# A change to a kernel

A Trainium2 kernel in raw Bass. Each change is traced through the code before it is run; then its result is given, and at the end why.

## The inputs

From the reference program:

~~~python
D_MODEL = 1024
BATCH = 1
SEQ = 512
DEPTH = 1
N_META = 16
RET_HEADS = 4
RET_QK_HEAD = 128
RET_V_HEAD = 256
RET_CHUNK = 128
ROPE_BASE = 10000.0
HY_WIDTH = D_MODEL
HY_SHORT_CONV = 3
HY_EMB_DIM = 33
HY_FILTER_ORDER = 64
HY_FAST_DECAY_PCT = 0.3
HY_SLOW_DECAY_PCT = 1.5
HY_DECAY_TARGET = 1e-2
N_EXPERTS = 16
EC_CAPACITY = 2
D_FF_EXPERT = 2 * D_MODEL
RMS_EPS = 1e-6
RET_QK_W = RET_HEADS * RET_QK_HEAD
RET_V_W = RET_HEADS * RET_V_HEAD
IN_SPLITS = (RET_QK_W, RET_QK_W, RET_V_W, RET_V_W, 3 * HY_WIDTH, D_MODEL, D_MODEL)
IN_PROJ_W = sum(IN_SPLITS)
kernel_name = 'hybrid_retention_hyena_ecmoe_encoder'
_drawn_inputs = setup_inputs
def setup_inputs(seed: int = 0) -> dict:
    key = jax.random.key(seed)
    ks = iter(jax.random.split(key, 40))
    f32 = jnp.float32
    L = DEPTH
    def nrm(shape, scale):
        return jax.random.normal(next(ks), shape, f32) * scale
    hh = jnp.arange(RET_HEADS, dtype=f32)
    decay_base = jnp.log(2.0 ** (5.0 + hh) - 1.0)
    return {
        'x': nrm((BATCH, SEQ, D_MODEL), 1.0),
        'meta_tokens': nrm((N_META, D_MODEL), 1.0),
        'norm1_g': 1.0 + nrm((L, D_MODEL), 0.01),
        'w_in': nrm((L, D_MODEL, IN_PROJ_W), D_MODEL ** -0.5),
        'ret_decay_fwd': decay_base[None] + nrm((L, RET_HEADS), 0.1),
        'ret_decay_bwd': decay_base[None] + nrm((L, RET_HEADS), 0.1),
        'ret_head_norm_g': 1.0 + nrm((L, RET_V_W), 0.01),
        'w_ret_out': nrm((L, RET_V_W, D_MODEL), RET_V_W ** -0.5),
        'hy_conv_w': nrm((L, HY_SHORT_CONV, 3 * HY_WIDTH), HY_SHORT_CONV ** -0.5),
        'hy_conv_b': nrm((L, 3 * HY_WIDTH), 0.01),
        'hy_filt_w1': nrm((L, HY_EMB_DIM, HY_FILTER_ORDER), HY_EMB_DIM ** -0.5),
        'hy_filt_b1': nrm((L, HY_FILTER_ORDER), 0.01),
        'hy_filt_w2': nrm((L, HY_FILTER_ORDER, HY_FILTER_ORDER), HY_FILTER_ORDER ** -0.5),
        'hy_filt_b2': nrm((L, HY_FILTER_ORDER), 0.01),
        'hy_filt_w3': nrm((L, HY_FILTER_ORDER, HY_FILTER_ORDER), HY_FILTER_ORDER ** -0.5),
        'hy_filt_b3': nrm((L, HY_FILTER_ORDER), 0.01),
        'hy_filt_freq': 1.0 + nrm((L, HY_FILTER_ORDER), 0.01),
        'hy_filt_w4': nrm((L, HY_FILTER_ORDER, 2 * HY_WIDTH), 0.1 * HY_FILTER_ORDER ** -0.5),
        'hy_skip': nrm((L, HY_WIDTH), 1.0),
        'w_hy_out': nrm((L, HY_WIDTH, D_MODEL), HY_WIDTH ** -0.5),
        'w_o': nrm((L, D_MODEL, D_MODEL), D_MODEL ** -0.5),
        'norm2_g': 1.0 + nrm((L, D_MODEL), 0.01),
        'w_router': nrm((L, D_MODEL, N_EXPERTS), D_MODEL ** -0.5),
        'w_exp_gate': nrm((L, N_EXPERTS, D_MODEL, D_FF_EXPERT), D_MODEL ** -0.5),
        'w_exp_up': nrm((L, N_EXPERTS, D_MODEL, D_FF_EXPERT), D_MODEL ** -0.5),
        'w_exp_down': nrm((L, N_EXPERTS, D_FF_EXPERT, D_MODEL), D_FF_EXPERT ** -0.5),
        'final_norm_g': 1.0 + nrm((D_MODEL,), 0.01),
    }
def setup_inputs(seed=0):
    import zlib
    import numpy as np
    out = dict(_drawn_inputs(seed))
    spreads = {}
    factors = {'norm1_g': 4.359,
     'ret_head_norm_g': 64.0,
     'hy_conv_b': 5.168,
     'hy_filt_b1': 8.0,
     'hy_filt_b2': 8.0,
     'hy_filt_b3': 8.0,
     'hy_filt_freq': 8.0,
     'norm2_g': 40.832,
     'final_norm_g': 31.413}
    for name, (base, spread) in spreads.items():
        noise = np.random.default_rng([zlib.crc32(name.encode()), seed]).standard_normal(out[name].shape)
        drawn = base * np.exp(spread * noise) if base else spread * noise
        out[name] = __import__('jax').numpy.asarray(drawn.astype(out[name].dtype))
    for name, factor in factors.items():
        out[name] = (out[name] * factor).astype(out[name].dtype)
    return out
~~~

## The kernel

This version passes the check below. Parts that the changes do not touch are left out, as marked.

~~~python
from contextlib import ExitStack
import concourse.bass as bass
from concourse import mybir
F32 = mybir.dt.float32
F16 = mybir.dt.float16
BF16 = mybir.dt.bfloat16
U32 = mybir.dt.uint32
ALU = mybir.AluOpType
ACT = mybir.ActivationFunctionType
AX_X = mybir.AxisListType.X
D, SEQ, NMETA, HEADS, DK, DV = 1024, 512, 16, 4, 128, 256
T = SEQ + NMETA
E, FF = 16, 2048
CAP = 2 * T // E
ROUNDS = -(-CAP // 8)
EPS = 1e-6
KD = D // 128
TS = [(0, NMETA)] + [(NMETA + 128 * i, 128) for i in range(SEQ // 128)]
NT = len(TS)
HT = T // 2
ROWS = [128, 128, 128, 128, 16]
# ... lines 22 to 30 stand in the diff
P0 = 512 - CUT
CW = 256
HALF = 512
# ... lines 34 to 50 left out
C_G1, C_RG, C_CW, C_CB, C_SK, C_DF, C_DB, C_WR, C_G2, N_PAR = 0, 8, 16, 88, 112, 120, 124, 128, 256, 264
C_TOK, C_EPS, N_CON = 0, 5, 8
# ... lines 53 to 76 left out
def job_list():
    jobs = []
    turn = [0]
    def add(name, sem, count, at=None):
        if at is None:
            at = turn[0] % 4
            turn[0] += 1
        jobs.append((name, sem, count, at))
# ... lines 85 to 137 left out
        for i in range(2):
            add(("YB", 2 * c + i), "mix_b", 2 * c + i + 1)
# ... lines 140 to 152 stand in the diff
SLOT = [at for _, _, _, at in JOBS]
BEFORE = [max([m for m in range(n) if SLOT[m] == SLOT[n]], default=None) for n in range(len(JOBS))]
NJ = len(JOBS)
LAST_JOB = []
for _n in range(NCH):
# ... lines 158 to 167 left out
    elif _n < C_O:
        _g = "GA" if _n < C_B else "GB"
        _c, _o = divmod(_n - (C_A if _n < C_B else C_B), 2)
# ... lines 171 to 188 stand in the diff
        SM, XN, YA, YB = 0, 4352, 4352 + 21120, 4352 + 2 * 21120
        RAW = YB + 16896
        SPL = RAW + 24576
        TOP = SPL + 24576
        END = TOP + 6 * 16384
        SPARE = RAW + 2 * 16384
        ctx.enter_context(nc.sbuf_tensor("arena", [128, (END + base - nc.sbuf_base) // 4 + 8], F32))
        def sb(name, shape, dt, off):
            return nc.alloc_sbuf_tensor_at(name, shape, dt, offset=base + off)
        S = {n: ctx.enter_context(nc.semaphore("s_" + n)) for n in SEMS}
# ... lines 199 to 205 stand in the diff
        con = sb("con", [128, N_CON], F32, SM + 1056)
        ident = sb("ident", [128, 128], F32, SM + 1088)
        ones = sb("ones", [128, 128], F32, SM + 1600)
        cw = sb("cw", [128, 24], F32, SM + 2112)
        ss = sb("ss", [128, 8], F32, SM + 2208)
        root = sb("root", [128, 8], F32, SM + 2240)
# ... lines 212 to 226 stand in the diff
        work = sb("work", [E, T], F32, XN + 18048)
        dft_g = sb("dft_g", [128, 4, 4, GF], F16, YA)
        dft_gx = sb("dft_gx", [128, 2, 2, GF], F16, YA + 8704)
        dft_y = sb("dft_y", [128, 4, 4, HT], F16, YA + 10880)
# ... lines 231 to 247 stand in the diff
        raw = [sb(f"raw{i}", [128, KD, CW], F32, RAW + 8192 * i) for i in range(3)]
        wsp = [sb(f"wsp{i}", [128, 2, KD, CW], F16, SPL + 8192 * i) for i in range(3)]
        slot = [sb(f"slot{i}", [128, 4096], F32, TOP + 16384 * i) for i in range(SLOTS)]
        spl_at = [YB, XN, RAW, RAW + 16384]
# ... lines 252 to 259 left out
        lrow = sb("lrow", [32, T], F32, TOP + 90880)
# ... lines 261 to 274 left out
        win = sb("win_t", [128, NK, HALF], F32, TOP + 47936)
# ... lines 276 to 304 left out
        def pair(n, a=0, b=1024, p=128):
            q = SLOT[n]
            return ps_all[0:p, 1024 * q + a:1024 * q + b]
        def full(n, p0=0, p1=128):
            q = SLOT[n]
            return ps_all[p0:p1, 1024 * q + P0:1024 * q + P0 + T]
        def dram(ap):
            return ap
        w = {k: A[k][0].rearrange("(k p) n -> p k n", p=128) for k in ("w_in", "w_ret_out", "w_hy_out", "w_o")}
        w_gate, w_up, w_down = A["w_exp_gate"][0], A["w_exp_up"][0], A["w_exp_down"][0]
        def gate_src(e, q):
            return w_gate[e].rearrange("(p k) n -> p k n", k=KD)[:, 2 * q:2 * q + 2, :]
# ... lines 317 to 323 stand in the diff
            return 512 * (t // TIL) + CAP * (t % TIL)
        def bank_of(b, base=0):
            return ps_all[:, base + 512 * b:base + 512 * b + TIL * CAP] if b < 2 else ps_all[:, base + 1024:base + 1024 + 4 * CAP]
# ... lines 327 to 330 left out
        def _(sp):
# ... lines 332 to 338 left out
            def load_first(c):
                src = gate_src(0, c) if c < 4 else up_src(0, c - 4)
                sp.dma_start(slot_dst(c, 2), src).then_inc(slot_in[c % SLOTS], 16)
            for n in range(NCH):
# ... lines 343 to 359 left out
                    sp.wait_ge(S["tile_done"], AT[("Y", 0, 3)] + 1)
                    sp.dma_start(win[:, :, :], A["c_win"][:, :, 1, :]).then_inc(S["win"], 16)
                if n == 14:
                    sp.wait_ge(S["tile_done"], AT[("Z", 1, NT - 1)] + 1)
                    sp.dma_start(cosT[:, :], A["c_cos"]).then_inc(S["tables"], 16)
                    sp.dma_start(sinT[:, :], A["c_sin"]).then_inc(S["tables"], 16)
                    sp.dma_start(utab[:, :], A["c_u"]).then_inc(S["tables"], 16)
                if n >= C_A + 1 and n < C_A + 5:
                    if n == C_A + 1:
                        sp.wait_ge(S["yain_split"], KD)
                    load_first(n - C_A - 1)
# ... lines 371 to 377 stand in the diff
            sp.wait_ge(S["tile_done"], AT[("WO", KD - 1)] + 1)
# ... lines 379 to 391 stand in the diff
            with sp.Fori(1, E) as e:
                for q in range(4):
# ... lines 394 to 402 left out
            sp.wait_ge(S["rows_landed"], 32 + 16 * E)
            for k in range(1, NT):
                sp.dma_start(hfin[:, k - 1, :], h_rows[TS[k][0]:TS[k][0] + 128, :]).then_inc(h_back[k - 1], 16)
            for k in range(1, NT):
                sp.wait_ge(S["fin_ready"], k)
                sp.dma_start(out[0, 128 * (k - 1):128 * k, :], hfin[:, k - 1, :]).then_inc(S["out_stored"], 16)
            sp.wait_ge(S["out_stored"], 16 * (NT - 1))
# ... lines 410 to 415 stand in the diff
            for pad in (fx[0][:, :], fx[1][:, :], zx[:, :, :], px[:, :, :]):
                nc.gpsimd.memset(pad, 0.0).then_inc(S["pads_zero"], 1)
            for hf in range(2):
# ... lines 419 to 428 left out
                        pool.wait_ge(S["tile_done"], AT[("ZT", 0, 2)] + 1)
# ... lines 430 to 433 left out
                for f in range(NT):
# ... lines 435 to 438 left out
                    nc.gpsimd.tensor_tensor(tz[0][0:p, :], tz[0][0:p, :], tz[1][0:p, :], ALU.subtract).then_inc(S["p_sub"], 1)
# ... lines 440 to 442 left out
                    nc.gpsimd.tensor_tensor(psp[:, f, 3, :], tz[2][:, :], psp[:, f, 2, :], ALU.subtract).then_inc(S["p_lo"], 1)
                    pool.wait_ge(S["p_hi"], 2 * n + 2)
                    nc.gpsimd.tensor_tensor(psp[:, f, 1, :], tz[0][:, :], psp[:, f, 0, :], ALU.subtract).then_inc(S["p_lo"], 1)
# ... lines 446 to 483 stand in the diff
            add_rows(E - 1)
        @block.scalar
        def _(act):
            act.dma_start(ident[:, :], A["c_ident"]).then_inc(S["consts"], 16)
            act.dma_start(par[:, :], A["p_par"]).then_inc(S["consts"], 16)
            act.dma_start(con[:, :], A["c_con"]).then_inc(S["consts"], 16)
# ... lines 490 to 496 left out
                    act.wait_ge(S["tile_done"], LAST_JOB[n - 3] + 1)
                nc.scalar.activation(wsp[n % 3][:, 0, :, :], raw[n % 3][:, :, :], ACT.Copy, scale=W_S).then_inc(S["raw_hi"], 1)
            eps = con[:, C_EPS:C_EPS + 1]
# ... lines 500 to 513 left out
            act.wait_ge(S["tile_done"], AT[("RB",)] + 1)
            nc.scalar.activation(rbc[:, :], full(AT[("RB",)]), ACT.Copy).then_inc(S["rb_in"], 1)
            def raw_x(j):
                act.wait_ge(S["tile_done"], AT[("X", j)] + 1)
# ... lines 518 to 529 left out
            def u_evac(u):
# ... lines 531 to 534 left out
                act.wait_ge(S["tile_done"], j + 1)
# ... lines 536 to 540 left out
                dst = x0c[i] if part == 2 else acc[u % 2]
                nc.scalar.activation(dst[:, :], full(j), ACT.Identity, scale=cw[:, ct:ct + 1],
                                     bias=par[:, C_CB + ct:C_CB + ct + 1]).then_inc(S["u_evac"], 1)
# ... lines 544 to 546 left out
            def filt_tile(hf, k):
                p = ROWS[k]
                for a, dst in enumerate((fp_, fm_)):
                    act.wait_ge(S["filt_win"], 2 * (hf * NK + k) + a + 1)
                    to = dst[:, k, 0, :] if k < 4 else fx[a][0:p, :]
# ... lines 552 to 583 left out
                    act.wait_ge(S["tile_done"], AT[("G", hf, g)] + 1)
# ... lines 585 to 588 left out
                act.wait_ge(S["tile_done"], j + 1)
# ... lines 590 to 592 left out
                    act.wait_ge(S["tile_done"], j + 1)
                    nc.scalar.activation(zt_t[:, k, 0, :, :].rearrange("p a n -> p (a n)"), pair(j), ACT.Copy, scale=Z_S).then_inc(S["zt_hi"], 1)
                j = AT[("ZT", hf, 2)]
                act.wait_ge(S["tile_done"], j + 1)
# ... lines 597 to 621 left out
                    act.wait_ge(S["tile_done"], j + 1)
# ... lines 623 to 629 left out
                    act.wait_ge(S["tile_done"], j + 1)
                    if hh:
                        act.wait_ge(S["tile_done"], AT[("N", hh - 1)] + 1)
# ... lines 633 to 635 left out
                act.wait_ge(S["tile_done"], j + 1)
# ... lines 637 to 640 left out
                    act.wait_ge(S["tile_done"], AT[("GR", j)] + 1)
# ... lines 642 to 649 left out
                    act.wait_ge(S["tile_done"], AT[("GA", j)] + 1)
# ... lines 651 to 657 left out
                    act.wait_ge(S["tile_done"], AT[("GB", j)] + 1)
# ... lines 659 to 669 left out
            def high_first(c):
                act.wait_ge(slot_in[c % SLOTS], 16 * (c // SLOTS + 1))
                if c >= RING:
                    act.wait_ge(S["chunk_used"], c - RING + 1)
                nc.scalar.activation(wh[c % RING][:, :], slot[c % SLOTS][:, :], ACT.Copy, scale=W_S).then_inc(S["w_hi"], 1)
            for j in range(KD):
                act.wait_ge(S["h2_ready"], j + 1)
                if j == 0:
                    act.wait_ge(S["tile_done"], AT[("YB", KD - 1)] + 1)
                elif j >= 3:
                    act.wait_ge(S["sq_acc"], j - 2)
                dst = sqr[j % 2] if j else sacc
                nc.scalar.activation(dst[:, :], h2t[:, j, :], ACT.Square).then_inc(S["h2_sq"], 1)
                if j == 0:
                    high_first(0)
                if j == 2:
                    high_first(1)
                if j == 5:
# ... lines 688 to 712 stand in the diff
                    src = ps_all[:, 1536 + 512 * b:1536 + 512 * b + 4 * CAP].rearrange("p (k c) -> p k c", k=4)
                    nc.scalar.activation(xcur[:, 4 * b:4 * b + 4, 0, :], src, ACT.Copy).then_inc(S["xcur_hi"], 1)
            def high(e, c):
                act.wait_ge(slot_in[(c + 2) % SLOTS], e * 32 + 16 * ((c + 2) // SLOTS))
                act.wait_ge(S["chunk_used"], e * MOE_CH + c - RING - 3)
                nc.scalar.activation(wh[c % RING][:, :], slot[(c + 2) % SLOTS][:, :], ACT.Copy, scale=W_S).then_inc(S["w_hi"], 1)
            def silu(done, e=None):
# ... lines 720 to 722 left out
                for b in range(BANKS):
                    nc.scalar.activation(span_of(hid, b), bank_of(b), ACT.Silu, scale=1.0 / W_S).then_inc(S["psum_free"], 1)
            def hidt_high(e, dst):
                act.wait_ge(S["psum_free"], e * 2 * BANKS + 2 * BANKS)
                nc.scalar.activation(dst[:, 0, :], hid[:, :], ACT.Copy).then_inc(S["hidt_hi"], 1)
            def ye_out(e, done, at):
# ... lines 729 to 744 stand in the diff
                    if c == 3:
                        if not second:
# ... lines 747 to 770 left out
        def _(dve):
            chain = [0]
            def link(ins):
                chain[0] += 1
                ins.then_inc(S["chain"], 1)
                dve.wait_ge(S["chain"], chain[0])
# ... lines 777 to 795 left out
                dve.wait_ge(S["tile_done"], AT[("X", j)] + 1)
# ... lines 797 to 823 left out
                dve.wait_ge(S["tile_done"], j + 1)
# ... lines 825 to 838 left out
            def conv(u):
# ... lines 840 to 851 left out
                ins = nc.vector.scalar_tensor_tensor(ac[:, :], up[:, 2:T + 2], w2, ac[:, :], ALU.mult, ALU.add)
# ... lines 853 to 858 left out
            def window(hf, k):
                j, p = AT[("FL", hf, k)], ROWS[k]
                dve.wait_ge(S["tile_done"], j + 1)
# ... lines 862 to 865 left out
                for i in range(2):
                    t = tmp[2 * (k % 2) + i]
                    ins = nc.vector.tensor_tensor(t[0:p, :], pair(j, 512 * i, 512 * i + 512, p), win[0:p, k, :], ALU.mult)
# ... lines 869 to 878 left out
            def fold(hf, g):
# ... lines 880 to 883 left out
                if a == 0:
                    ins = nc.vector.scalar_tensor_tensor(gsp[:, 3 + part, a, :], pair(j, 0, 512), G_S, odd, ALU.mult, ALU.subtract)
                else:
                    ins = nc.vector.scalar_tensor_tensor(gsp[:, 3 + part, a, :], pair(j, 0, 512), -G_S, odd, ALU.mult, ALU.add)
# ... lines 888 to 898 left out
            def spectrum(hf, f):
                p, n, j = FS[f][1], hf * NT + f, AT[("Z", hf, f)]
                tz = tmz[4 * (f % 2):4 * (f % 2) + 4]
                dve.wait_ge(S["tile_done"], j + 1)
# ... lines 903 to 907 left out
                for t, (a, b) in enumerate(((0, 0), (1, 1), (0, 1), (1, 0))):
                    ins = nc.vector.tensor_tensor(tz[t][0:p, :], pair(j, 512 * a, 512 * a + 512, p), gsp[0:p, f, b, :], ALU.mult)
# ... lines 910 to 919 left out
                dve.wait_ge(S["tile_done"], j + 1)
# ... lines 921 to 984 left out
                dve.wait_ge(S["tile_done"], j + 1)
# ... lines 986 to 1012 left out
                    dve.wait_ge(S["tile_done"], j + 1)
# ... lines 1014 to 1032 left out
                    dve.wait_ge(S["tile_done"], AT[("YA", j)] + 1)
                    dve.wait_ge(S["gate_ready"], j + 1)
                    nc.vector.scalar_tensor_tensor(mix32[:, j, :], full(AT[("YA", j)]), MIX_S / (W_S * YA_S), sgt[j % 2][:, :],
                                                   ALU.mult, ALU.mult).then_inc(S["mix_a"], 1)
# ... lines 1037 to 1040 left out
                    dve.wait_ge(S["tile_done"], AT[("YB", j)] + 1)
# ... lines 1042 to 1057 left out
            def low_first(c):
                dve.wait_ge(S["w_hi"], c + 1)
                nc.vector.scalar_tensor_tensor(wl[c % RING][:, :], slot[c % SLOTS][:, :], W_S, wh[c % RING][:, :],
                                               ALU.mult, ALU.subtract).then_inc(S["w_lo"], 1)
            dve.wait_ge(S["xt_again"], 16)
            for j in range(KD):
                n = AT[("WO", j)]
                dve.wait_ge(S["tile_done"], n + 1)
# ... lines 1066 to 1068 left out
                if j == 2:
                    low_first(0)
                if j == 4:
                    low_first(1)
            n = AT[("L",)]
# ... lines 1074 to 1095 stand in the diff
                link(nc.vector.max(v8, work[:, :]))
                link(nc.vector.max_index(i8, v8, work[:, :]))
                if r < ROUNDS - 1:
                    link(nc.vector.match_replace(work[:, :], v8, work[:, :], -1.0))
            nc.vector.tensor_copy(idxf[:, :], idxu[:, :]).then_inc(S["idx_found"], 1)
# ... lines 1101 to 1106 stand in the diff
                for b in range(2):
                    dve.wait_ge(S["xcur_hi"], e * 2 + b + 1)
                    src = ps_all[:, 1536 + 512 * b:1536 + 512 * b + 4 * CAP].rearrange("p (k c) -> p k c", k=4)
                    nc.vector.tensor_tensor(xcur[:, 4 * b:4 * b + 4, 1, :], src, xcur[:, 4 * b:4 * b + 4, 0, :], ALU.subtract).then_inc(S["xcur_lo"], 1)
            def low(e, c):
                dve.wait_ge(S["w_hi"], e * MOE_CH + c - 3)
# ... lines 1113 to 1117 left out
                for b in range(BANKS):
                    nc.vector.scalar_tensor_tensor(span_of(hid, b), bank_of(b), HID_S / W_S, span_of(hid, b), ALU.mult, ALU.mult).then_inc(S["psum_free"], 1)
            def hidt_low(e, dst):
# ... lines 1121 to 1129 stand in the diff
            def moe(e, last):
                for c in range(MOE_CH):
                    low(e, c)
# ... lines 1133 to 1150 left out
        def _(pe):
            def begin(name):
                n = AT[name]
                if BEFORE[n] is not None:
                    _, sem, count, _ = JOBS[BEFORE[n]]
                    pe.wait_ge(S[sem], count)
                return n
            def end(ins):
                ins.then_inc(S["tile_done"], 1)
            def wide(n, p, terms, before=lambda i: None):
                for i, (l, r) in enumerate(terms):
                    before(i)
                    for a, b, c in ((0, CUT, P0), (CUT, T, 512)):
                        last = nc.tensor.matmul(pair(n, c, c + b - a, p), l, r[:, a:b],
# ... lines 1165 to 1174 left out
            def tokens(n, c, k, src):
                s0, p = TS[k]
                ws = wsp[c % 3]
                i = 0
                for kk in range(KD):
                    for l, r in three([src[:, kk, q, s0:s0 + p] for q in range(2)], [ws[:, q, kk, :] for q in range(2)]):
                        last = nc.tensor.matmul(pair(n, 0, CW, p), l, r, start=i == 0, stop=i == 3 * KD - 1)
# ... lines 1182 to 1196 left out
            def turn_x(j):
                n = begin(("X", j))
                for k, (s0, p) in enumerate(TS):
                    c = P0 + s0
                    last = nc.tensor.transpose(pair(n, c, c + p), htok[0:p, k, 128 * j:128 * j + 128], ident[0:p, 0:p])
# ... lines 1202 to 1385 left out
            def squares(src, stop):
                for a, b, c in ((0, CUT, P0), (CUT, T, 512)):
                    last = nc.tensor.matmul(pair(lg, c, c + b - a, 32), sel[:, :], src[:, a:b], start=False, stop=stop)
                return last
            for j in range(KD):
# ... lines 1391 to 1394 left out
                if j == 1:
                    begin(("L",))
                    pe.wait_ge(S["wr_ready"], KD + 1)
                    pe.wait_ge(S["sel_ready"], 2)
                if j:
                    logits(j - 1)
            pe.wait_ge(S["sq_acc"], KD - 2)
            squares(sacc, False)
# ... lines 1403 to 1439 stand in the diff
                for kk in range(2):
                    k = 2 * q + kk
                    for t in range(16):
                        if k == 0 and t % TIL == 0 and freed is not None:
# ... lines 1444 to 1446 left out
                        at = tile_at(t)
                        dst = ps_all[:, at:at + CAP]
                        nc.tensor.matmul(dst, lo, xcur[:, k, 0, :], start=k == 0 and t % TIL == 0, stop=False, skip_group_check=True)
                        nc.tensor.matmul(dst, hi, xcur[:, k, 0, :], start=False, stop=False, skip_group_check=True)
                        last = nc.tensor.matmul(dst, hi, xcur[:, k, 1, :], start=False, stop=k == KD - 1, skip_group_check=True)
                last.then_inc(S["chunk_used"], 1)
            def down(q, src, at):
                i = q % RING
                for s in range(4):
                    t = 4 * q + s
                    l = [src[:, p, CAP * t:CAP * t + CAP] for p in range(2)]
                    for n in range(2):
                        dst = ps_all[0:CAP, at + 512 * n:at + 512 + 512 * n]
# ... lines 1460 to 1462 left out
                        last = nc.tensor.matmul(dst, l[1], wh[i][:, f:f + 512], start=False, stop=t == 15)
                last.then_inc(S["chunk_used"], 1)
            def split_there(n):
                pe.wait_ge(S["w_hi"], n)
                pe.wait_ge(S["w_lo"], n)
            def x_there(e):
                pe.wait_ge(S["xcur_hi"], e * 2 + 2)
# ... lines 1470 to 1480 stand in the diff
                        split_there(e * MOE_CH + i * 4 + q - 3)
                        project_x(q, e * 2 * BANKS + i * BANKS - 2)
                if not last:
# ... lines 1484 to 1500 left out
def shape_tables():
# ... lines 1502 to 1511 left out
    def rows(a, spans):
        o = np.zeros((128, len(spans)) + a.shape[1:], a.dtype)
        for k, (s0, p) in enumerate(spans):
            o[:p, k] = a[s0:s0 + p]
        return o
    def stacked(hi, lo):
        o = np.zeros((128,) + hi.shape[1:], np.float16)
        for at, a in ((0, hi), (32, hi), (64, lo)):
# ... lines 1520 to 1533 left out
    full = [FS[f] for f in FULL]
# ... lines 1535 to 1550 left out
    for k, (s0, p) in enumerate(TS):
        con[:, C_TOK + k] = s0 + np.arange(128)
    con[:, C_EPS] = EPS
    return {
# ... lines 1555 to 1560 stand in the diff
    }
def kernel(**inputs):
# ... lines 1563 to 1570 left out
    p_par = np.concatenate(
        [by_feature(a["norm1_g"][0]), by_feature(a["ret_head_norm_g"][0])]
        + [by_feature(a["hy_conv_w"][0, t]) for t in range(3)]
        + [by_feature(a["hy_conv_b"][0]), by_feature(a["hy_skip"][0]),
           np.broadcast_to(a["ret_decay_fwd"], (128, HEADS)), np.broadcast_to(a["ret_decay_bwd"], (128, HEADS)),
           a["w_router"][0].reshape(KD, 128, E).transpose(1, 0, 2).reshape(128, KD * E), by_feature(a["norm2_g"][0])], 1)
    w1 = np.zeros((64, 64), f32)
# ... lines 1578 to 1585 stand in the diff
    feeds, aps = {}, {}
    for n, x in arrays.items():
        x = np.ascontiguousarray(x)
# ... lines 1589 to 1597 stand in the diff
~~~

## The check

Each version is built for the chip and then run in the instruction-level simulator with its race detector on. The run must end, and the outputs must be finite and agree with the reference within bounds. A version can fail by a data race, a semaphore race, a deadlock, NaN or inf, wrong values, a read of memory that it has not written, or a refusal by the build. The simulator fills memory that was never written with NaN and refuses most reads of bytes that still belong to an earlier tile. The race detector takes semaphore waits and drains, with what follows from them, as order. Queue order serves between TensorE's matmuls and transposes, except in the row-tile case below; on another engine it does not order a compute instruction's write after an earlier compute instruction's read, whatever the distance. It also counts as data races, when nothing orders them, two engines on one PSUM bank and 32-partition quadrant, reads included; two matmuls from different row tiles of one tiling mode into one bank and quadrant; and two Pool instructions in which different Q7 cores both read or both write the same 16 partitions, the cores being counted from each operand's start partition. A wait on an engine's compute instruction covers its earlier compute instructions. Most reads of SBUF or PSUM bytes last written under another tensor's name are refused, padding included.

## Change 1, to the kernel above

~~~diff
--- before.py
+++ after.py
@@ -22,9 +22,10 @@
 NK = len(ROWS)
 MID = 2
 FULL = [0, 1, 3, 4]
-RT = 88
-NR = T // RT
-R0 = 512 - 3 * RT
+RS = [(NMETA + 128 * i, 128) for i in range(SEQ // 128)] + [(0, 32)]
+NR = len(RS)
+HROWS = [128, 128, 128, 128, NMETA]
+NP = SEQ + 64
 FS = [(0, 128), (128, 128), (256, 16), (272, 128), (400, 128)]
 GF = 272
 CUT = TS[3][0]
@@ -140,13 +141,16 @@
     for j in range(KD):
         add(("WO", j), "h2_ready", j + 1, j % 3)
     add(("L",), "lg_copy", 1, 3)
-    add(("RT", 0), "xr_ready", 1, 0)
     add(("TL",), "lg_sub", 1, 1)
-    add(("RT", 1), "xr_ready", 2, 2)
+    add(("RX", 0), "xs_out", 1, 0)
+    add(("RX", 1), "xs_out", 2, 2)
     add(("AT",), "work_in", 1, 1)
-    for k in range(2, NR):
-        add(("RT", k), "xr_ready", k + 1, 2 * (k % 2))
-    add(("C",), "cols_in", 2, 1)
+    add(("RX", 2), "xs_out", 3, 3)
+    add(("RX", 3), "xs_out", 4, 0)
+    add(("RX", 4), "xs_out", 5, 2)
+    for k, at in enumerate((3, 0, 2, 3, 0)):
+        add(("RH", k), "hr_ready", k + 1, at)
+    add(("C",), "cols_in", 3, 1)
     return jobs
 JOBS = job_list()
 AT = {name: n for n, (name, _, _, _) in enumerate(JOBS)}
@@ -171,18 +175,18 @@
         LAST_JOB.append(AT[(("YA" if _n < C_B else "YB") if _o else _g, 2 * _c + 1)])
     else:
         LAST_JOB.append(AT[("WO", 2 * (_n - C_O) + 1)])
-SEMS = ("consts ones_ready filt_params dft_fwd dft_inv win tables h_tok xt_saved xt_again g2_row gf_row out_stored "
+SEMS = ("consts ones_ready filt_params dft_fwd dft_inv win tables h_tok xt_saved xt_again gf_row out_stored "
         "rms1_warm rms1_sq rms1_sqd rms1_root rb_diag rb_in xt_raw xt_raw_act xs_ready x_hi x_split_even x_split_odd border conv_w "
         "raw_hi raw_lo tile_done filt_arg filt_red sin_ready pads_zero hps_hi hps_lo w4_sum w4_hi w4_lo "
         "u_evac u_used filt_win filt_hi filt_dup filt_lo filt_low g_odd g_fold g_mid z_fold zt_hi zt_dup zt_split "
         "z_skip z_mul p_sub p_sum p_hi p_dup p_lo p_low y_done yb_prod yb_hi yb_split "
         "dec_exp dec_ln dec_neg mask_arg mask_ready rot_mul rot_a rot_ready v_evac sc_ready sq_ready rms_root rms_inv "
         "silu_ready og_ready yain_prod yain_hi yain_split gate_ready mix_a mix_b mix_sum mix_hi mix_split h2_ready "
-        "wr_ready sel_ready h2_sq sq_acc lg_copy rms2_root rms2_inv hr_ready xs2_ready xr_ready lg_sub lg_exp lg_aff work_in "
-        "idx_found cols_in x_in xe_done chain w_hi w_lo xcur_hi xcur_lo "
+        "wr_ready sel_ready h2_sq sq_acc lg_copy rms2_root rms2_inv hr_ready lg_sub lg_exp lg_aff work_in "
+        "gd_ready id_ready xr_hi xs_out xr_lo iota_in p_first p_ready g_out g_in idx_found cols_in xe_done chain w_hi w_lo xcur_hi xcur_lo "
         "chunk_used psum_free hidt_hi hidt_lo ye_ready rows_landed "
         "fin_sq fin_root fin_inv fin_ready").split()
-def build(nc, A, out, xn2_rows, h_rows, xt_rows):
+def build(nc, A, out, h_rows, xt_rows):
     ctx = ExitStack()
     with ctx:
         base = (nc.sbuf_base + 63) // 64 * 64
@@ -199,7 +203,6 @@
         raw_in = [ctx.enter_context(nc.semaphore(f"s_raw_in{i}")) for i in range(3)]
         slot_in = [ctx.enter_context(nc.semaphore(f"s_slot_in{i}")) for i in range(SLOTS)]
         h_saved = [ctx.enter_context(nc.semaphore(f"s_h_saved{i}")) for i in range(2)]
-        x_saved = [ctx.enter_context(nc.semaphore(f"s_x_saved{i}")) for i in range(2)]
         h_back = [ctx.enter_context(nc.semaphore(f"s_h_back{k}")) for k in range(NT - 1)]
         ps_all = ctx.enter_context(nc.psum_tensor("ps_all", [128, 4096], F32))
         par = sb("par", [128, N_PAR], F32, SM)
@@ -212,15 +215,17 @@
         rinv = sb("rinv", [128, 8], F32, SM + 2272)
         dec = sb("dec", [128, 32], F32, SM + 2304)
         rgs = sb("rgs", [128, 8], F32, SM + 2432)
-        lgs = sb("lgs", [RT, NR, E], F32, SM + 2464)
-        lmax = sb("lmax", [RT, NR], F32, SM + 2848)
-        lsum = sb("lsum", [RT, NR], F32, SM + 2880)
+        lgs = sb("lgs", [128, NR, E], F32, SM + 2464)
+        lmax = sb("lmax", [128, NR], F32, SM + 2848)
+        lsum = sb("lsum", [128, NR], F32, SM + 2880)
         vals = sb("vals", [E, 8 * ROUNDS], F32, SM + 2912)
         idxu = sb("idxu", [E, 8 * ROUNDS], U32, SM + 3200)
         idxf = sb("idxf", [E, 8 * ROUNDS], F32, SM + 3488)
         gate = sb("gate", [CAP, E], F32, SM + 3776)
         tok = sb("tok", [CAP, E], U32, SM + 3840)
         warm = sb("warm", [128, 8], F32, SM + 3904)
+        id16 = sb("id16", [CAP, CAP], F16, SM + 3936)
+        tokf = sb("tokf", [CAP, E], F32, SM + 4096)
         xnt = sb("xnt", [128, KD, 2, T], F16, XN)
         wrp = sb("wrp", [128, KD, 32], F32, XN + 16896)
         sel = sb("sel", [128, 32], F32, XN + 17920)
@@ -231,17 +236,21 @@
         dft_yx = sb("dft_yx", [128, 2, HT], F16, YA + 19328)
         yain = sb("yain", [128, KD, 2, T], F16, YA)
         h2t = sb("h2t", [128, KD, T], F32, YA)
-        g2b = sb("g2b", [128, D], F32, YA + 16896)
+        gdiag = sb("gdiag", [128, KD, 128], F32, YA + 16896)
         ybin = sb("ybin", [128, KD, 2, T], F16, YB)
         zeo = sb("zeo", [128, 2, 4, HT], F32, YB + 8448)
         xcur = sb("xcur", [128, KD, 2, CAP], F16, YA)
         hidt = sb("hidt", [128, 2, 16 * CAP], F16, YA + 2112)
         hid = sb("hid", [128, 16 * CAP], F32, YA + 6336)
         ye = sb("ye", [CAP, D], F32, YA + 10560)
-        xg = sb("xg", [CAP, D], F32, YA + 14656)
+        pick = sb("pick", [CAP, NP], F16, YA + 14656)
+        pickt = sb("pickt", [128, NR, CAP], F16, YA + 15808)
+        xmeta = sb("xmeta", [64, D], F16, YA + 16896)
+        iota = sb("iota", [CAP, NP], F16, YA + 18944)
         hidt_end = sb("hidt_end", [128, 2, 16 * CAP], F16, XN + 16384)
-        hr = [sb(f"hr{i}", [RT, D], F32, SPARE + 4096 * i) for i in range(2)]
-        xr = [sb(f"xr{i}", [RT, D], F32, SPARE + 8192 + 4096 * i) for i in range(2)]
+        xs2 = [sb(f"xs2_{i}", [128, D], F32, RAW + 16384 + 4096 * i) for i in range(2)]
+        hr = [sb(f"hr{i}", [128, D], F32, RAW + 24576 + 4096 * i) for i in range(2)]
+        xrow = sb("xrow", [128, NR - 1, 2, D], F16, SPARE)
         hfin = sb("hfin", [128, NT - 1, D], F32, SPARE)
         gfb = sb("gfb", [128, D], F32, TOP)
         junk2 = sb("junk2", [128, D], F32, TOP + 4096)
@@ -317,7 +326,7 @@
         def up_src(e, q):
             return w_up[e].rearrange("(p k) n -> p k n", k=KD)[:, 2 * q:2 * q + 2, :]
         def down_src(e, q):
-            return w_down[e].rearrange("(t p) n -> p t n", p=128)[:, 4 * q:4 * q + 4, :]
+            return w_down[e].rearrange("(q p s) n -> q p s n", p=128, s=4)[q]
         def slot_dst(n, rows):
             return slot[n % SLOTS][:, :].rearrange("p (k n) -> p k n", k=rows)
         def tile_at(t):
@@ -371,7 +380,6 @@
                 if n == C_B + 2:
                     sp.wait_ge(S["tile_done"], AT[("YA", KD - 1)] + 1)
                     sp.dma_start(h2t[:, :, :], xt_rows.rearrange("p (k t) -> p k t", k=KD)).then_inc(S["xt_again"], 16)
-                    sp.dma_start(g2b[:, :], A["norm2_g"][0].partition_broadcast(128)).then_inc(S["g2_row"], 16)
             for c in (6, 7):
                 sp.wait_ge(S["w_lo"], c - SLOTS + 1)
                 load_first(c)
@@ -379,13 +387,11 @@
             load_first(4)
             sp.wait_ge(S["tile_done"], AT[("TL",)] + 1)
             load_first(5)
-            for k in range(NR):
-                if k < 4:
-                    sp.wait_ge(S["hr_ready"], k + 1)
-                    sp.dma_start(h_rows[RT * k:RT * k + RT, :], hr[k % 2][:, :]).then_inc(h_saved[k % 2], 16)
-                sp.wait_ge(S["xr_ready"], k + 1)
-                sp.dma_start(xn2_rows[RT * k:RT * k + RT, :], xr[k % 2][:, :]).then_inc(x_saved[k % 2], 16)
-            sp.wait_ge(S["x_in"], 16)
+            sp.wait_ge(S["tile_done"], AT[("RX", NR - 1)] + 1)
+            sp.dma_start(iota[:, :], A["c_iota"]).then_inc(S["iota_in"], 16)
+            for k in range(3):
+                sp.wait_ge(S["hr_ready"], k + 1)
+                sp.dma_start(h_rows[RS[k][0]:RS[k][0] + 128, :], hr[k % 2][:, :]).then_inc(h_saved[k % 2], 16)
             def load(e, c, src, rows):
                 sp.wait_ge(S["w_lo"], e * MOE_CH + c - SLOTS - 3)
                 sp.dma_start(slot_dst(c + 2, rows), src).then_inc(slot_in[(c + 2) % SLOTS], 16)
@@ -410,6 +416,8 @@
         @block.gpsimd
         def _(pool):
             nc.gpsimd.memset(ones[:, :], 1.0).then_inc(S["ones_ready"], 1)
+            pool.wait_ge(S["consts"], 48)
+            nc.gpsimd.tensor_copy(id16[:, :], ident[0:CAP, 0:CAP]).then_inc(S["id_ready"], 1)
             for j in range(0, KD, 2):
                 pool.wait_ge(S["x_hi"], j + 1)
                 nc.gpsimd.tensor_tensor(xnt[:, j, 1, :], xs[j % 4][:, :], xnt[:, j, 0, :], ALU.subtract).then_inc(S["x_split_even"], 1)
@@ -446,38 +454,42 @@
             for i in range(8):
                 pool.wait_ge(S["rot_mul"], i + 1)
                 nc.gpsimd.tensor_tensor(qk[:, i, :], rot[0][:, :], rot[1][:, :], ALU.add).then_inc(S["rot_ready"], 1)
+            pool.wait_ge(S["tile_done"], AT[("YA", KD - 1)] + 1)
+            for j in range(KD):
+                nc.gpsimd.tensor_scalar(gdiag[:, j, :], ident[:, :], par[:, C_G2 + j:C_G2 + j + 1], None, ALU.mult).then_inc(S["gd_ready"], 1)
             for j in range(1, KD - 1):
                 pool.wait_ge(S["h2_sq"], j + 1)
                 if j > 1:
                     pool.wait_ge(S["sq_acc"], j - 1)
                 nc.gpsimd.tensor_tensor(sacc[:, :], sacc[:, :], sqr[j % 2][:, :], ALU.add).then_inc(S["sq_acc"], 1)
-            pool.wait_ge(S["g2_row"], 16)
+            def low_rows(k):
+                pool.wait_ge(S["xs_out"], k + 1)
+                if k < NR - 1:
+                    nc.gpsimd.tensor_tensor(xrow[:, k, 1, :], xs2[k % 2][:, :], xrow[:, k, 0, :], ALU.subtract).then_inc(S["xr_lo"], 1)
+                else:
+                    pool.wait_ge(S["xr_lo"], k)
+                    nc.gpsimd.tensor_tensor(xmeta[32:64, :], xs2[k % 2][0:32, :], xmeta[0:32, :], ALU.subtract).then_inc(S["xr_lo"], 1)
             for k in range(NR):
-                pool.wait_ge(S["xs2_ready"], k + 1)
-                nc.gpsimd.tensor_tensor(xr[k % 2][:, :], xr[k % 2][:, :], g2b[0:RT, :], ALU.mult).then_inc(S["xr_ready"], 1)
-            def fetch(e):
-                if e:
-                    pool.wait_ge(S["xe_done"], e)
-                pool.indirect_dma_start(xg[:, :], None, xn2_rows[:, :],
-                                        bass.IndirectOffsetOnAxis(ap=tok[:, e:e + 1], axis=0)).then_inc(S["x_in"], 16)
+                low_rows(k)
+            pool.wait_ge(S["xr_lo"], NR)
+            for k in range(3, NR):
+                pool.wait_ge(S["hr_ready"], k + 1)
+                nc.gpsimd.dma_start(h_rows[RS[k][0]:RS[k][0] + HROWS[k], :], hr[k % 2][0:HROWS[k], :]).then_inc(S["rows_landed"], 16)
+            def choose(e):
+                pool.wait_ge(S["g_out"], e)
+                nc.gpsimd.tensor_scalar(pick[:, :], iota[:, :], tokf[:, e:e + 1], None, ALU.is_equal).then_inc(S["p_ready"], 1)
             def add_rows(e):
                 pool.wait_ge(S["ye_ready"], e + 1)
                 if e == 0:
-                    for i in range(2):
-                        pool.wait_ge(h_saved[i], 32)
+                    pool.wait_ge(h_saved[0], 32)
+                    pool.wait_ge(h_saved[1], 16)
                 pool.wait_ge(S["rows_landed"], 32 + 16 * e)
                 pool.indirect_dma_start(h_rows[:, :], bass.IndirectOffsetOnAxis(ap=tok[:, e:e + 1], axis=0),
                                         ye[:, :], None, compute_op=ALU.add).then_inc(S["rows_landed"], 16)
-            for i in range(2):
-                pool.wait_ge(x_saved[i], 48)
-            pool.wait_ge(S["cols_in"], 2)
-            fetch(0)
-            for k in (4, 5):
-                pool.wait_ge(S["hr_ready"], k + 1)
-                nc.gpsimd.dma_start(h_rows[RT * k:RT * k + RT, :], hr[k % 2][:, :]).then_inc(S["rows_landed"], 16)
+            pool.wait_ge(S["cols_in"], 3)
             for e in range(E):
                 if e + 1 < E:
-                    fetch(e + 1)
+                    choose(e + 1)
                 if e >= 2:
                     add_rows(e - 2)
             add_rows(E - 2)
@@ -688,25 +700,34 @@
                     nc.scalar.activation(warm[:, 1:2], ones[:, 0:1], ACT.Sqrt).then_inc(S["rms1_warm"], 1)
             n = AT[("TL",)]
             act.wait_ge(S["tile_done"], n + 1)
-            nc.scalar.activation(root[0:RT, 0:NR], pair(n, 0, 32 * NR, RT).rearrange("p (k e) -> p k e", e=32)[:, :, E], ACT.Sqrt,
-                                 bias=eps[0:RT, :], scale=1.0 / D).then_inc(S["rms2_root"], 1)
+            nc.scalar.activation(root[:, 0:NR], pair(n, 0, 32 * NR).rearrange("p (k e) -> p k e", e=32)[:, :, E], ACT.Sqrt,
+                                 bias=eps, scale=1.0 / D).then_inc(S["rms2_root"], 1)
             def rows_h(k):
-                act.wait_ge(S["tile_done"], AT[("RT", k)] + 1)
+                p = HROWS[k]
+                act.wait_ge(S["tile_done"], AT[("RH", k)] + 1)
                 if k >= 2:
                     act.wait_ge(h_saved[k % 2], 16 * (k // 2))
-                nc.scalar.activation(hr[k % 2][:, :], pair(AT[("RT", k)], p=RT), ACT.Copy).then_inc(S["hr_ready"], 1)
+                nc.scalar.activation(hr[k % 2][0:p, :], pair(AT[("RH", k)], p=p), ACT.Copy).then_inc(S["hr_ready"], 1)
             def rows_x(k):
+                p = RS[k][1]
+                act.wait_ge(S["tile_done"], AT[("RX", k)] + 1)
                 if k >= 2:
-                    act.wait_ge(x_saved[k % 2], 16 * (k // 2))
-                nc.scalar.activation(xr[k % 2][:, :], pair(AT[("RT", k)], p=RT), ACT.Copy, scale=rinv[0:RT, k:k + 1]).then_inc(S["xs2_ready"], 1)
-            rows_h(0)
+                    act.wait_ge(S["xr_lo"], k - 1)
+                src = pair(AT[("RX", k)], p=p).rearrange("t (p k) -> t k p", k=KD)
+                dst = xrow[:, k, 0, :] if k < NR - 1 else xmeta[0:32, :]
+                for to, sem in ((dst, "xr_hi"), (xs2[k % 2][0:p, :], "xs_out")):
+                    nc.scalar.activation(to.rearrange("t (k p) -> t k p", k=KD), src, ACT.Copy, scale=rinv[0:p, k:k + 1]).then_inc(S[sem], 1)
             act.wait_ge(S["lg_sub"], 1)
             nc.scalar.activation(lgs[:, :, :], lgs[:, :, :], ACT.Exp).then_inc(S["lg_exp"], 1)
             act.wait_ge(S["rms2_inv"], 1)
-            rows_x(0)
-            for k in range(1, NR):
+            for k in range(NR):
+                rows_x(k)
+            for k in range(NR):
                 rows_h(k)
-                rows_x(k)
+            high_first(2)
+            def pick_out(e):
+                act.wait_ge(S["g_out"], e + 1)
+                nc.scalar.activation(pickt[:, :, :].rearrange("p k c -> p (k c)"), ps_all[:, 2560:2560 + NR * CAP], ACT.Copy).then_inc(S["g_in"], 1)
             def evac_x(e):
                 act.wait_ge(S["xe_done"], e + 1)
                 for b in range(2):
@@ -729,16 +750,20 @@
                 act.wait_ge(S["chunk_used"], done)
                 act.wait_ge(S["rows_landed"], e * 16 + 32)
                 nc.scalar.activation(ye[:, :], ps_all[0:CAP, at:at + 1024], ACT.Copy, scale=gate[:, bass.ds(e, 1)]).then_inc(S["ye_ready"], 1)
-            high_first(2)
-            high_first(3)
+            pick_out(0)
             evac_x(0)
-            for c in range(4, 8):
+            act.wait_ge(S["xr_lo"], NR)
+            for c in range(3, 8):
                 if c == 7:
                     silu(4)
+                    pick_out(1)
                 high_first(c)
             evac_x(1)
             def moe(e, second, last):
                 for c in range(MOE_CH):
+                    if c == 4 and not last:
+                        act.wait_ge(S["xe_done"], e + 1)
+                        pick_out(e + 1)
                     if c == 7:
                         silu(e * MOE_CH, e)
                     high(e, c)
@@ -1074,22 +1099,22 @@
             dve.wait_ge(S["tile_done"], n + 1)
             nc.vector.tensor_copy(lrow[:, :], full(n, 0, 32)).then_inc(S["lg_copy"], 1)
             n = AT[("TL",)]
-            lt = pair(n, 0, 32 * NR, RT).rearrange("p (k e) -> p k e", e=32)
+            lt = pair(n, 0, 32 * NR).rearrange("p (k e) -> p k e", e=32)
             dve.wait_ge(S["rms2_root"], 1)
-            nc.vector.reciprocal(rinv[0:RT, 0:NR], root[0:RT, 0:NR]).then_inc(S["rms2_inv"], 1)
+            nc.vector.reciprocal(rinv[:, 0:NR], root[:, 0:NR]).then_inc(S["rms2_inv"], 1)
             dve.wait_ge(S["rms2_inv"], 1)
-            link(nc.vector.tensor_tensor(lgs[:, :, :], lt[:, :, 0:E], rinv[0:RT, 0:NR].unsqueeze(2).to_broadcast([RT, NR, E]), ALU.mult))
+            link(nc.vector.tensor_tensor(lgs[:, :, :], lt[:, :, 0:E], rinv[:, 0:NR].unsqueeze(2).to_broadcast([128, NR, E]), ALU.mult))
             link(nc.vector.tensor_reduce(lmax[:, :], lgs[:, :, :], AX_X, ALU.max))
-            nc.vector.tensor_tensor(lgs[:, :, :], lgs[:, :, :], lmax[:, :].unsqueeze(2).to_broadcast([RT, NR, E]),
+            nc.vector.tensor_tensor(lgs[:, :, :], lgs[:, :, :], lmax[:, :].unsqueeze(2).to_broadcast([128, NR, E]),
                                     ALU.subtract).then_inc(S["lg_sub"], 1)
             dve.wait_ge(S["lg_exp"], 1)
             link(nc.vector.tensor_reduce(lsum[:, :], lgs[:, :, :], AX_X, ALU.add))
             link(nc.vector.reciprocal(lsum[:, :], lsum[:, :]))
-            nc.vector.tensor_tensor(lgs[:, :, :], lgs[:, :, :], lsum[:, :].unsqueeze(2).to_broadcast([RT, NR, E]),
+            nc.vector.tensor_tensor(lgs[:, :, :], lgs[:, :, :], lsum[:, :].unsqueeze(2).to_broadcast([128, NR, E]),
                                     ALU.mult).then_inc(S["lg_aff"], 1)
             n = AT[("AT",)]
             dve.wait_ge(S["tile_done"], n + 1)
-            nc.vector.tensor_copy(work[:, :], pair(n, R0, R0 + T, E)).then_inc(S["work_in"], 1)
+            nc.vector.tensor_copy(work[:, :], full(n, 0, E)).then_inc(S["work_in"], 1)
             dve.wait_ge(S["work_in"], 1)
             for r in range(ROUNDS):
                 v8, i8 = vals[:, 8 * r:8 * r + 8], idxu[:, 8 * r:8 * r + 8]
@@ -1101,6 +1126,10 @@
             dve.wait_ge(S["idx_found"], 1)
             j = AT[("C",)]
             dve.wait_ge(S["tile_done"], j + 1)
+            nc.vector.tensor_copy(tokf[:, :], pair(j, 0, E, CAP)).then_inc(S["cols_in"], 1)
+            dve.wait_ge(S["cols_in"], 1)
+            dve.wait_ge(S["iota_in"], 16)
+            nc.vector.tensor_scalar(pick[:, :], iota[:, :], tokf[:, 0:1], None, ALU.is_equal).then_inc(S["p_first"], 1)
             nc.vector.tensor_copy(tok[:, :], pair(j, 0, E, CAP)).then_inc(S["cols_in"], 1)
             nc.vector.tensor_scalar(gate[:, :], pair(j, E, 2 * E, CAP), 1.0 / (W_S * HID_S), None, ALU.mult).then_inc(S["cols_in"], 1)
             def split_x(e):
@@ -1121,9 +1150,11 @@
                 dve.wait_ge(S["hidt_hi"], e + 1)
                 nc.vector.tensor_tensor(dst[:, 1, :], hid[:, :], dst[:, 0, :], ALU.subtract).then_inc(S["hidt_lo"], 1)
             low_first(2)
-            low_first(3)
             split_x(0)
-            for c in range(4, 8):
+            dve.wait_ge(h_saved[0], 32)
+            dve.wait_ge(h_saved[1], 16)
+            dve.wait_ge(S["rows_landed"], 32)
+            for c in range(3, 8):
                 low_first(c)
             gated(8, BANKS)
             split_x(1)
@@ -1403,37 +1434,65 @@
             logits(KD - 1)
             pe.wait_ge(S["h2_sq"], KD)
             end(squares(sqr[(KD - 1) % 2], True))
-            def rows(k):
-                n = begin(("RT", k))
+            def rows_x(k):
+                n, (s0, p) = begin(("RX", k)), RS[k]
                 for j in range(KD):
-                    last = nc.tensor.transpose(pair(n, 128 * j, 128 * j + 128, RT), h2t[:, j, RT * k:RT * k + RT], ident[:, :])
+                    last = nc.tensor.matmul(pair(n, 128 * j, 128 * j + 128, p), h2t[:, j, s0:s0 + p], gdiag[:, j, :], start=True, stop=True)
                 end(last)
-            rows(0)
+            def rows_h(k):
+                n, s0, p = begin(("RH", k)), RS[k][0], HROWS[k]
+                for j in range(KD):
+                    last = nc.tensor.transpose(pair(n, 128 * j, 128 * j + 128, p), h2t[:, j, s0:s0 + p], ident[:, :])
+                end(last)
             n = begin(("TL",))
             pe.wait_ge(S["lg_copy"], 1)
-            for k in range(NR):
-                last = nc.tensor.transpose(pair(n, 32 * k, 32 * k + 32, RT), lrow[:, RT * k:RT * k + RT], ident[0:32, 0:32])
+            for k, (s0, _) in enumerate(RS):
+                last = nc.tensor.transpose(pair(n, 32 * k, 32 * k + 32), lrow[:, s0:s0 + 128], ident[0:32, 0:32])
             end(last)
-            rows(1)
+            pe.wait_ge(S["gd_ready"], KD)
+            rows_x(0)
+            rows_x(1)
             n = begin(("AT",))
             pe.wait_ge(S["lg_aff"], 1)
-            for k in range(NR):
-                last = nc.tensor.transpose(pair(n, R0 + RT * k, R0 + RT * k + RT, E), lgs[:, k, :], ident[0:RT, 0:RT])
+            for k, (s0, _) in enumerate(RS):
+                p = HROWS[k]
+                last = nc.tensor.transpose(pair(n, P0 + s0, P0 + s0 + p, E), lgs[0:p, k, :], ident[0:p, 0:p])
             end(last)
             for k in range(2, NR):
-                rows(k)
+                rows_x(k)
+            for k in range(NR):
+                rows_h(k)
             n = begin(("C",))
             pe.wait_ge(S["idx_found"], 1)
             for a, src in enumerate((idxf, vals)):
                 last = nc.tensor.transpose(pair(n, E * a, E * a + E, CAP), src[:, 0:CAP], ident[0:E, 0:E])
             end(last)
-            pe.wait_ge(S["cols_in"], 2)
+            def pick_rows(e):
+                if e is None:
+                    pe.wait_ge(S["id_ready"], 1)
+                    pe.wait_ge(S["p_first"], 1)
+                    pe.wait_ge(S["hr_ready"], NR)
+                else:
+                    pe.wait_ge(S["p_ready"], e)
+                    pe.wait_ge(S["g_in"], e)
+                for k in range(NR):
+                    p = 128 if k < NR - 1 else 64
+                    last = nc.tensor.matmul(ps_all[0:p, 2560 + CAP * k:2560 + CAP * k + CAP], pick[:, 128 * k:128 * k + p], id16[:, :], start=True, stop=True)
+                last.then_inc(S["g_out"], 1)
             def gather(e):
-                pe.wait_ge(S["x_in"], 16 * e + 16)
+                pe.wait_ge(S["g_in"], e + 1)
                 for kk in range(KD):
                     c = 1536 + 512 * (kk // 4) + CAP * (kk % 4)
-                    last = nc.tensor.transpose(ps_all[:, c:c + CAP], xg[:, kk:kk + KD * 127 + 1:KD], ident[0:CAP, 0:CAP])
+                    f = 128 * kk
+                    for k in range(NR - 1):
+                        for q in range(2):
+                            nc.tensor.matmul(ps_all[:, c:c + CAP], xrow[:, k, q, f:f + 128], pickt[:, k, :], start=k == 0 and q == 0, stop=False)
+                    last = nc.tensor.matmul(ps_all[:, c:c + CAP], xmeta[:, f:f + 128], pickt[0:64, NR - 1, :], start=False, stop=True)
                 last.then_inc(S["xe_done"], 1)
+            pick_rows(None)
+            pe.wait_ge(S["cols_in"], 3)
+            pe.wait_ge(S["xr_lo"], NR)
+            pe.wait_ge(S["xr_hi"], NR)
             gather(0)
             def project_x(q, freed):
                 i = q % RING
@@ -1470,11 +1529,15 @@
                 pe.wait_ge(S["xcur_lo"], e * 2 + 2)
             x_there(0)
             for i in range(2):
+                if i:
+                    pick_rows(1)
                 for q in range(4):
                     split_there(4 * i + q + 1)
                     project_x(q, 1 if i else None)
             gather(1)
             def moe(e, second, last):
+                if not last:
+                    pick_rows(e + 1)
                 with pe.Fori(0, 2) as i:
                     x_there(e)
                     for q in range(4):
@@ -1555,6 +1618,7 @@
         "c_dft_g": fwd_g, "c_dft_gx": fwd_gx, "c_dft_z": fwd_z, "c_dft_zx": fwd_zx, "c_dft_y": inv, "c_dft_yx": inv_x,
         "c_win": rows((wnd / (HD_S * W4_S)).astype(f32).reshape(T, 2, HALF)[order], times),
         "c_feat": feat, "c_con": con, "c_ident": np.eye(128, dtype=f32),
+        "c_iota": np.broadcast_to(np.concatenate([np.arange(NMETA, T), np.arange(NMETA), -np.ones(16), np.arange(NMETA), -np.ones(16)]), (CAP, NP)).astype(np.float16),
         "c_cos": np.concatenate([cos, cos]).astype(f32),
         "c_sin": np.concatenate([sin, -sin]).astype(f32),
         "c_u": (np.arange(UW)[None, :] - U0 - np.arange(128)[:, None]).astype(f32),
@@ -1578,8 +1642,9 @@
     w1[:33] = a["hy_filt_w1"][0]
     p_filt = np.concatenate([w1, a["hy_filt_w2"][0], a["hy_filt_w3"][0]]
                             + [a[n][0][:, None] for n in ("hy_filt_b1", "hy_filt_b2", "hy_filt_b3", "hy_filt_freq")], 1)
-    arrays = {n: a[n] for n in ("x", "meta_tokens", "w_in", "w_ret_out", "hy_filt_w4", "w_hy_out", "w_o", "norm2_g",
+    arrays = {n: a[n] for n in ("x", "meta_tokens", "w_in", "w_ret_out", "hy_filt_w4", "w_hy_out", "w_o",
                                 "w_exp_gate", "w_exp_up", "w_exp_down", "final_norm_g")}
+    arrays["w_exp_down"] = a["w_exp_down"].reshape(E, 4, 4, 128, D).transpose(0, 1, 3, 2, 4).reshape(a["w_exp_down"].shape)
     arrays.update(shape_tables())
     arrays.update(p_par=p_par, p_filt=p_filt)
     nc = bacc.Bacc("TRN2", target_bir_lowering=False, num_devices=1)
@@ -1589,9 +1654,8 @@
         feeds[f"in_{n}"] = x
         aps[n] = nc.dram_tensor(f"in_{n}", x.shape, mb.dt.from_np(x.dtype), kind="ExternalInput").ap()
     out = nc.dram_tensor("out", (1, SEQ, D), F32, kind="ExternalOutput").ap()
-    xn2_rows = nc.dram_tensor("xn2_rows", (T, D), F32, kind="Internal").ap()
     h_rows = nc.dram_tensor("h_rows", (T, D), F32, kind="Internal").ap()
     xt_rows = nc.dram_tensor("xt_rows", (128, KD * T), F32, kind="Internal").ap()
-    build(nc, aps, out, xn2_rows, h_rows, xt_rows)
+    build(nc, aps, out, h_rows, xt_rows)
     r = run(nc, [feeds], core_ids=[0])
     return r.results[0]["out"]
~~~

### Trace

1. Hunks in order.
- Constants: `RS` is (16,128), (144,128), (272,128), (400,128), (0,32). `NR`=5, `HROWS` ends in 16, `NP`=576.
- Jobs: `RT` becomes `RX` 0..4 and `RH` 0..4; `C`'s entry now gives `cols_in` 3.
- Semaphores: ten names in; four names and two `x_saved` out. `xn2_rows` goes.
- SBUF: `id16`, `tokf` in SM. `gdiag`, `pick`, `pickt`, `xmeta`, `iota` in YA. `xs2` in RAW, `hr` at RAW+24576, which is SPL. `xrow` at SPARE.
- SP: `down_src` layout, `g2b` load removed, `iota` load, three `hr` saves.
- Pool: `id16`, `gdiag`, `low_rows`, two `h_rows` stores, `choose`.
- ACT: `rows_x`, `rows_h`, `pick_out`. DVE: `tokf`, first `pick`, waits before chunk 3.
- PE: `RX` by matmul, `pick_rows` into column 2560, new `gather`.
- Host: `c_iota`, permuted `w_exp_down`.

2. Job order against PE order. The list gives L, TL, RX0, RX1, AT, RX2, RX3, RX4, RH0..RH4, C, and PE ends them in that order. Slots: RX0 follows WO6 in slot 0. RX1 follows WO5 in slot 2. RX2 in slot 3 waits `lg_copy`. RX3 waits `xs_out` 1, and RX4 waits `xs_out` 2. RH0, RH1, RH2 wait `xs_out` 3, 4, 5. RH3 and RH4 wait `hr_ready` 1 and 2. C follows AT through `work_in`. `xs_out` is ACT's second read of the tile, and each count matches its predecessor.

3. Router shapes. TL reads `lrow[:, s0:s0+128]`, at most 400+128=528=T, and for k=4 it takes 0..127, so all 128 rows of `lgs` are finite. AT uses columns P0+s0 with P0=240: 256, 384, 512, 640, and 240 with width 16. None crosses 512, and together they fill 240..767, exactly `full(n, 0, E)`.

4. SBUF bytes. `id16` is SM+3936..4068, `tokf` 4096..4160, below 4352. `pick` is YA+14656..15808, `pickt` ends at 16468, `xmeta` is 16896..18944, `iota` ends at 20096, `gdiag` is 16896..20992, below 21120. `xrow` takes 16384 from SPARE and ends at TOP. END does not change.

5. Can `gdiag` be overwritten while read? `xmeta` is first written by ACT in `rows_x(4)`, after `tile_done` of RX4, the last reader. `iota` is loaded after the same count. The Pool writes `gdiag` after YA's last tile, the condition the `g2b` load had on the same 4096 bytes. Its operands `ident` and `par` follow `pool.wait_ge(S["consts"], 48)`, three loads of 16. PE waits `gd_ready` 8.

6. `pick` and `pickt` lie inside `h2t`. DVE writes `pick` after `tile_done` of C, behind all RH transposes. ACT writes `pickt` after `g_out`, which is later still.

7. Feature order. RX gives h times g per token. ACT maps column p*8+k to k*128+p. `gather` takes `f = 128 * kk`, so partition p holds feature 8p+kk, as the removed stride-8 slice of `xg` did. Both planes enter, so high plus low is restored.

8. Token choice. `c_iota` is 16..527, 0..15, sixteen -1, 0..15, sixteen -1: 576 values, all exact in fp16. The last block's rows 0..31 meet high `xmeta` and 32..63 meet low. The duplicate tokens 16..31 meet -1 and contribute zero.

9. Is the shifted Pool write safe? `xmeta[32:64]` is written by cores 0 and 1 while earlier full-height instructions write those partitions from cores 2 and 3. The Trainium skill's GPSIMD page warns that consecutive Pool instructions do not synchronise the cores. `pool.wait_ge(S["xr_lo"], k)` with k=4 stands in front, covering earlier Pool work, and `pool.wait_ge(S["xr_lo"], NR)` stands behind. Both sides are closed.

10. `xs2` reuse. For k=2 ACT waits `xr_lo` 1, for k=4 it waits 3, so the Pool has read k-2. `xs_out` comes after `xr_hi` on ACT, so the Pool's wait covers both writes.

11. `hr` reuse. k=2 waits `h_saved[0]` 16, k=3 waits `h_saved[1]` 16, k=4 waits `h_saved[0]` 32. SP stores k=0,1,2; the Pool stores 400..527 and 0..15, so every row of `h_rows` is written. `add_rows(0)` waits 32, 16 and `rows_landed` 32.

12. Chunk 3 takes `spl_at[3]`=RAW+16384..32768, over `xs2` and `hr`. ACT waits `xr_lo` 5 before `high_first(3)`. DVE waits 32, 16 and `rows_landed` 32 before `low_first(3)`. The declarations of `wh` and `wl` are left out; 8192 bytes high then 8192 low fits these waits. The `xs2` writes also follow L, so the old `raw` readers are finished.

13. PSUM column 2560 is bank 5. Five blocks of 66 end at 2890. The first `pick_rows` waits `hr_ready` 5, so RH2 in slot 2 has been evacuated. The last block writes 64 partitions while ACT copies 128: is the rest unwritten? RH2 and RX1 filled all 1024 columns at 128 partitions, so it is finite, and `gather` reads only `pickt[0:64, NR - 1, :]`. The `at` of `down` is left out, so its distance from bank 5 cannot be shown.

14. `gather` groups. `start` is set once per kk, and each group ends before the next starts. The PSUM page says `first_mm` clears bits, not data, so finished columns remain. Banks 3 and 4 are free after `cols_in` 3 and `hr_ready` 5. Contractions of 128 and 64 rows are not two row tiles of one mode.

15. Pick hand-over, by hand. First: DVE `p_first`, `g_out` 1, ACT `g_in` 1, `xe_done` 1. `choose(1)` waits `g_out` 1 and gives `p_ready` 1; `pick_rows(1)` waits `p_ready` 1 and `g_in` 1, giving `g_out` 2. `pick_out(1)` comes after `evac_x(0)`, hence after `gather(0)` read `pickt`. Middle, e=7: `pick_rows(8)` waits 8 and 8 and gives `g_out` 9; `pick_out(8)` waits `xe_done` 8 and `g_out` 9; `gather(8)` would need `g_in` 9. Last: `choose(15)` gives `p_ready` 15, used in moe(14); moe(15) skips.

16. Could this cycle? At startup ACT does `high_first(2)`, `pick_out(0)`, `evac_x(0)`; DVE does `low_first(2)` then `split_x(0)`; PE waits only for these. `pick_out(1)` stands after `silu(4)`, whose four chunks precede `pick_rows(1)`. In steady state `choose(e+1)` follows `add_rows(e-3)`, whose `ye_ready` belongs to an expert finished earlier. No new cycle shows in the printed lines.

17. `iota_in` is waited by DVE before `p_first`; Pool inherits it through `g_out`. `tokf` is guarded by `cols_in` 1 before DVE uses it as a scalar, which the Vector page requires on one engine.

18. Down weights. The host order is q, p, s; `"(q p s) n -> q p s n"` yields row s of block q as original row 512q+128s+p, the former t=4q+s. The dtypes of all new matmuls agree within each pair. Semaphores grow by four.

19. Every suspicion in printed code closes. The riskiest new access is the Pool write of `xmeta[32:64]`, closed by `pool.wait_ge(S["xr_lo"], k)`. The residual risk lies in the unseen `at` and the `wh`/`wl` placement. The forecast is a pass.

Verdict before the run: it passes the check (chance of passing: 84 in 100).

### Result

The version passed the check. It also gave the right result on a Trainium2 chip.

## Why change 1 passed

A near version failed with a data race:

~~~text
PsumBankConflict: PSUM bank conflict (core 0): PE WRITE(ps_all) and the earlier Activation READ(ps_all) both use PSUM bank 5, partitions 0-31, and nothing orders them: the earlier instruction is Activation instruction #307 and engine PE is only synchronized with Activation instructions through #306.
Prior Instruction I-1431 : ACT Activation wait:S[s_h_saved0]>=16 out=[dt.float32@hr0_94_set:[[1024, 128], [1, 1024]]] in=[dt.float32@ps_all_set+2048:[[4096, 128], [1, 1024]], 0, 1, 0] func=ActivationFunctionType.Copy  update:S[s_hr_ready]++1
[cut]
~~~

From that version to this one:

~~~diff
--- before.py
+++ after.py
@@ -1472,4 +1472,5 @@
                     pe.wait_ge(S["id_ready"], 1)
                     pe.wait_ge(S["p_first"], 1)
+                    pe.wait_ge(S["hr_ready"], NR)
                 else:
                     pe.wait_ge(S["p_ready"], e)
~~~

The easiest place to break is the first `pick_rows`. It writes `ps_all` from column 2560, in bank 5, without `begin`, so no job-table wait protects it. RH 2 sits in slot 2, columns 2048 to 3071, banks 4 and 5, and ACT reads all of it in `rows_h(2)`.

The other PE waits do not cover that read. `begin` for RH 3 and RH 4 waits `hr_ready` 1 and 2, C waits `work_in`, and `p_first` comes from DVE, whose printed path follows `tile_done` and not ACT's copy. In this version `pe.wait_ge(S["hr_ready"], NR)` waits for 5, past RH 2's count of 3. The same wait also precedes `gather(0)`, whose bank 4 columns lie in slot 2.

The near version lacks only that line. Its message names the ACT read at `ps_all_set+2048`, 1024 columns wide, into `hr0`, waiting `s_h_saved0` 16. That is `rows_h(2)`. PE is ordered only through #306, likely `rows_h(1)`, which fits `hr_ready` 2. The PE write is not printed by id and is likely the first `pick_rows`.

The rule that two engines may not share a bank and quadrant without order comes from the PSUM page, the check and the message.

The trace in hindsight. The forecast was right. Step 13 decided it: "The first `pick_rows` waits `hr_ready` 5, so RH2 in slot 2 has been evacuated", which is what the near run shows to be needed. Step 19 ranked the Pool write of `xmeta[32:64]` as riskiest; no run shows a version without its wait.

Step 16 is false in "PE waits only for these": PE also waits `id_ready` and `xr_lo` 5 from Pool and `cols_in` 3 from DVE before `gather(0)`. None closes a cycle.

Step 12 rested on the left-out `wh` and `wl` placement, step 13 on the left-out `at`. The pass settles both for the simulator, and that no deadlock occurs.

To carry over. When a change writes PSUM at a fixed column outside the slot scheme that orders tile reuse, find every slot whose banks cover that column, and check that the writer waits for the last read by another engine there.
